# A change to a kernel

A Trainium2 kernel in Tile. Each change is traced through the code before it is run; then its result is given, and at the end why.

## The inputs

From the reference program:

~~~python
D_MODEL = 1024
BATCH = 1
SEQ = 256
DEPTH = 2
CHUNK = 64
Q_BLOCK = 128
SSD_HEADS = 8
SSD_HEAD_DIM = 64
SSD_WIDTH = SSD_HEADS * SSD_HEAD_DIM
SSD_GROUPS = 2
SSD_STATE = 128
SSD_CONV = 4
SSD_CHUNK = CHUNK
DIFF_HEADS = 4
DIFF_HEAD_DIM = 64
DIFF_V_DIM = 2 * DIFF_HEAD_DIM
DIFF_WIDTH = DIFF_HEADS * DIFF_V_DIM
ROT_DIM = DIFF_HEAD_DIM // 4
ROPE_THETA = 500000.0
MIX_WIDTH = SSD_WIDTH + DIFF_WIDTH
CONV_CH = SSD_WIDTH + 2 * SSD_GROUPS * SSD_STATE
QK_WIDTH = DIFF_HEADS * 2 * DIFF_HEAD_DIM
IN_SPLITS = (SSD_WIDTH, SSD_WIDTH + CONV_CH, SSD_WIDTH + CONV_CH + SSD_HEADS,
             SSD_WIDTH + CONV_CH + SSD_HEADS + QK_WIDTH,
             SSD_WIDTH + CONV_CH + SSD_HEADS + 2 * QK_WIDTH)
IN_COLS = SSD_WIDTH + CONV_CH + SSD_HEADS + 2 * QK_WIDTH + DIFF_WIDTH
D_FF = 2816
FFN_RES_WEIGHT = 0.5
DEEPNORM_ALPHA = (2 * DEPTH) ** 0.25
DEEPNORM_BETA = (8 * DEPTH) ** -0.25
N_SUB = 3
LN_EPS = 1e-5
~~~

The reference program's inputs, by name, type and shape:

~~~text
x: float32 [1, 256, 1024]
c: float32 [1, 1024]
positions: int32 [1, 256]
w_ada: float32 [2, 1024, 9216]
b_ada: float32 [2, 9216]
w_ffn_in: float32 [2, 2, 1024, 5632]
w_ffn_out: float32 [2, 2, 2816, 1024]
w_in: float32 [2, 1024, 3080]
conv_w: float32 [2, 4, 1024]
conv_b: float32 [2, 1024]
dt_bias: float32 [2, 8]
a_log: float32 [2, 8]
d_skip: float32 [2, 8]
ssd_norm_w: float32 [2, 512]
diff_lambda: float32 [2, 4, 64]
subln_w: float32 [2, 128]
w_out: float32 [2, 1024, 1024]
ln_g: float32 [2, 3, 1024]
ln_b: float32 [2, 3, 1024]
~~~

## The kernel

This version passes the check below. Parts that the changes do not touch are left out, as marked.

~~~python
import math
from contextlib import ExitStack
import numpy as np
import concourse.bass as bass
import concourse.tile as tile
from concourse import mybir
from concourse.masks import make_identity
# ... lines 8 to 13 stand in the diff
AX = mybir.AxisListType
PSUM = bass.MemoryType.PSUM
P = 128
D = 1024
KT = D // P
SEQ = 256
T = SEQ // P
DEPTH = 2
DFF = 2816
BC = 256
NB = DFF // BC
N_SUB = 3
ALPHA = (2 * DEPTH) ** 0.25
EPS = 1e-5
HEADS = 8
HD = 64
CHUNK = 64
# ... lines 31 to 39 stand in the diff
    ctx: ExitStack,
    tc: tile.TileContext,
    x_in: bass.AP,
    c_in: bass.AP,
    positions: bass.AP,
    w_ada: bass.AP,
    b_ada: bass.AP,
# ... lines 47 to 61 left out
):
    nc = tc.nc
    V, S, G, PE = nc.vector, nc.scalar, nc.gpsimd, nc.tensor
    cp = ctx.enter_context(tc.tile_pool(name="cp", bufs=1))
    wp = ctx.enter_context(tc.tile_pool(name="wp", bufs=NW))
    rp = ctx.enter_context(tc.tile_pool(name="rp", bufs=NRAW))
    hp = ctx.enter_context(tc.tile_pool(name="hp", bufs=NDEF + LAG))
    tp = ctx.enter_context(tc.tile_pool(name="tp", bufs=2))
    sm = ctx.enter_context(tc.tile_pool(name="sm", bufs=3))
# ... lines 71 to 73 left out
    def wtile(shape, name, dt=F32):
        return wp.tile([P] + list(shape), dt, tag="w", name=name)
    def mps(name):
        return pms.tile([P, 512], F32, tag="ms", name=name)
# ... lines 78 to 80 left out
        return pacc.tile([P, D], F32, tag="acc", name=name)
    def f(ap):
        return ap.bitcast(F32)
    def mm3(o, lh, ll, rh, rl, first, last):
        PE.matmul(o, lhsT=lh, rhs=rh, start=first, stop=False)
        PE.matmul(o, lhsT=lh, rhs=rl, start=False, stop=False)
        PE.matmul(o, lhsT=ll, rhs=rh, start=False, stop=last)
    def split(src, hi, lo):
        S.copy(hi, src)
        V.tensor_tensor(lo, src, f(hi), op=ALU.subtract)
    ident = cp.tile([P, P], F32, name="ident")
    make_identity(nc, ident)
    ones = cp.tile([P, P], F32, name="ones")
    G.memset(ones, 1.0)
    tri = cp.tile([P, P], F32, name="tri")
    G.affine_select(out=tri, in_=ones, compare_op=ALU.is_ge, fill=0.0, base=0,
                    pattern=[[1, P]], channel_multiplier=-1)
    gtm = cp.tile([P, P], F32, name="gtm")
    G.affine_select(out=gtm, in_=ones, compare_op=ALU.is_gt, fill=0.0, base=0,
                    pattern=[[-1, P]], channel_multiplier=1)
    neghalf = cp.tile([P, 16], F32, name="neghalf")
    G.memset(neghalf, -0.5)
    xs = cp.tile([P, T, D], F32, name="xs")
    uH = cp.tile([P, T, KT, P], F32R, name="uH")
    uL = cp.tile([P, T, KT, P], F32R, name="uL")
    def rstd(ms, n, name):
        r = sm.tile([P, 16], F32, tag="rs", name=name)
        G.tensor_tensor(r[:, :n], ms, neghalf[:, :n], op=ALU.pow)
        return r
    items = []
    pos = {"load": 0, "hi": 0, "lo": 0}
    raws, tiles, done = {}, {}, {}
    late = []
    def plan(kind, key, src):
# ... lines 115 to 155 stand in the diff
            k = pos["lo"]
            if k >= 2 * len(items):
# ... lines 158 to 175 stand in the diff
        upto(kind, key)
        return tiles.pop((kind, key))
    def flush():
# ... lines 179 to 184 stand in the diff
        nc.sync.dma_start(crow, c_in.rearrange("o (k p) -> (o k) p", p=P))
        brs = []
        for l in range(DEPTH):
# ... lines 188 to 199 stand in the diff
            bt = cp.tile([P, 72], F32, name=f"bcol{l}")
            V.tensor_copy(bt, pb[:, :72])
            bcol.append(bt)
    mods, gates, adas = {}, {}, {}
    def plan_ada(l, ch, q, pe=False):
        plan("adp" if pe else "ada", (l, ch, q), w_ada[l, q * 256:(q + 1) * 256, ch * D:(ch + 1) * D])
    def plan_mod(l, s):
        return [(l, 3 * s + w, q) for w in range(2) for q in range(4)]
    def plan_gate(l, s):
        return [(l, 3 * s + 2, q) for q in range(4)]
    def ada_step(key, raw, k):
        l, ch, q = key
        kt = 2 * q + k
        s, w = divmod(ch, 3)
        if kt == 0:
            adas[l, ch] = wtile([D], f"ada{l}_{ch}")
            if w == 2:
                G.memset(adas[l, ch], 0.0)
# ... lines 218 to 226 stand in the diff
    def adp_step(key, raw, k):
        l, ch, q = key
        kt = 2 * q + k
        s, w = divmod(ch, 3)
        if kt == 0:
            if (l, s) == (0, 0):
                adp[l, ch] = gps(f"adp{l}_{ch}")
            elif adp["free"] is None:
                two = aps(f"adp{l}_{ch}")
# ... lines 236 to 242 stand in the diff
            PE.matmul(pa[j:j + 1, :], lhsT=cT[:, kt:kt + 1], rhs=raw[:, h * 512:(h + 1) * 512],
                      start=(q == 0), stop=(q == 3), tile_position=(0, j))
        if kt == KT - 1:
            late.append(lambda: adp_post(l, s, w, adp.pop((l, ch))))
    def adp_post(l, s, w, pa):
        ch = 3 * s + w
        cpy = wtile([512], f"adc{l}_{ch}")
        S.copy(cpy, pa)
        if w == 2:
            adp["free"] = None
            gr = wtile([D], f"gate{l}_{s}")
# ... lines 254 to 270 stand in the diff
        if w == 0:
            mods[l, s] = sm.tile([P, 2, KT], F32, tag="mod", name=f"mod{l}_{s}", bufs=3)
        md = mods[l, s]
        bc = bcol[l][:, ch * KT:(ch + 1) * KT]
        if w == 0:
            V.tensor_tensor(md[:, 0, :], pp[:, :KT], bc, op=ALU.add)
        else:
            V.scalar_tensor_tensor(md[:, 1, :], pp[:, :KT], 1.0, bc, op0=ALU.add, op1=ALU.add)
    def ada_post(l, s, w, acc):
        ch = 3 * s + w
        if w == 2:
            gr = wtile([D], f"gate{l}_{s}")
            gates[l, s] = gr
            half = 1.0 if s == 1 else 0.5
            for h in range(2):
                pp = mps(f"pg{l}_{s}_{h}")
# ... lines 287 to 350 stand in the diff
        lb = wtile([D], f"lb{l}_{s}")
        nc.sync.dma_start(lb, ln_b[l, s].partition_broadcast(P))
        slb = sm.tile([P, 1], F32, tag="slb", name=f"slb{l}_{s}", bufs=2)
        S.activation(lb, lb, AF.Identity, accum_out=slb)
        return lg, lb, slb
    def next_sub(l, s):
        if s < N_SUB - 1:
            return l, s + 1
        return (l + 1, 0) if l < DEPTH - 1 else None
# ... lines 360 to 394 stand in the diff
            for fn in table.get(i, ()):
                fn()
        return gap
    H1 = lambda: hi(1)
    H2 = lambda: hi(2)
    ST = lambda: step(1)
    def form_a(o, t, w):
        for kt in range(KT):
            wh, wl = w[kt // 4]
            mm3(o, uH[:, t, kt, :], uL[:, t, kt, :], wh[:, kt % 4, :], wl[:, kt % 4, :], kt == 0, kt == KT - 1)
    def form_b(o, w, j):
        sl = slice(j * P, (j + 1) * P)
        for kt in range(KT):
            wh, wl = w[kt // 4]
            mm3(o, wh[:, kt % 4, sl], wl[:, kt % 4, sl], uH[:, :, kt, :], uL[:, :, kt, :], kt == 0, kt == KT - 1)
    class Ffn:
# ... lines 411 to 444 left out
        def htile(self, b):
            self.hts[b] = (hp.tile([P, 2, SEQ], F32R, tag="hH", name=f"hH{self.nm}_{b}"),
                           hp.tile([P, 2, SEQ], F32R, tag="hL", name=f"hL{self.nm}_{b}"))
        def evac(self, o, name):
            sg = tp.tile([P, BC], F32, tag="sg", name="sg" + name)
# ... lines 450 to 462 left out
        def turn_a(self, t, b):
# ... lines 464 to 467 left out
            pt = mps(f"ph{self.nm}_{t}{b}")
# ... lines 469 to 477 left out
        def out_mm(self, t, b, j, halves=(0, 1)):
# ... lines 479 to 482 left out
            hH, hL = self.hts[b]
# ... lines 484 to 493 left out
        def rest(self, nxt):
            w0 = self.mark[NA]
# ... lines 496 to 511 left out
            upto("rows", f"o{self.nm}_{0}")
# ... lines 513 to 515 left out
            rows = None
            for b in range(NA, NB):
                step(self.mark[b] - pos["lo"])
                w = self.weights(b)
# ... lines 520 to 526 stand in the diff
                    step((target - pos["lo"] + 1 - j) // (2 - j))
                    o = gps(f"ob{self.nm}_{b}{j}")
                    form_b(o[:, 0:BC], w[0], j)
                    form_b(o[:, BC:2 * BC], w[1], j)
                    self.out_both(b - 1, j)
                    hf = self.evac(o, f"b{self.nm}_{b}{j}")
                    hH, hL = self.hts[b]
                    split(hf, hH[:, j, :], hL[:, j, :])
                    flush()
# ... lines 536 to 538 left out
            for h in range(2):
                for b in range(NB - NDEF, NB):
                    for j in range(2):
                        self.out_mm(1, b, j, (h,))
            if nxt is None:
                for t in range(T):
                    finish(self.l, self.s, t, self.accs[t], rows, gaps({}))
                return
# ... lines 547 to 552 stand in the diff
    nega = cp.tile([P, DEPTH * HEADS], F32, name="nega")
    dtb = cp.tile([P, DEPTH * HEADS], F32, name="dtb")
    dsk = cp.tile([P, DEPTH * HEADS], F32, name="dsk")
    def setup_mixer():
        inv = np.float32(ROPE_THETA) ** (-np.arange(8, dtype=np.float32) * np.float32(2.0) / np.float32(16))
        posi = sm.tile([P, T], I32, tag="posi", name="posi", bufs=1)
        for t in range(T):
            nc.sync.dma_start(posi[:, t:t + 1], positions[0:1, t * P:(t + 1) * P].rearrange("o p -> p o"))
        posf = sm.tile([P, T], F32, tag="posf", name="posf", bufs=1)
        V.tensor_copy(posf, posi)
        ang = sm.tile([P, T, 8], F32, tag="ang", name="ang", bufs=1)
# ... lines 564 to 566 left out
        kk = sm.tile([P, T, 8], F32, tag="kk", name="kk", bufs=1)
        V.tensor_scalar(kk, ang, inv2pi, None, op0=ALU.mult)
        V.tensor_scalar(kk, kk, MAGIC, None, op0=ALU.add)
        V.tensor_scalar(kk, kk, MAGIC, None, op0=ALU.subtract)
        c1 = 6.28125
        c2 = float(np.float32(np.float32((2 * math.pi - c1) * 2 ** 20).astype(np.int32)) / 2 ** 20)
        c3 = 2 * math.pi - c1 - c2
# ... lines 574 to 578 left out
        S.activation(sh, ang, AF.Sin, scale=0.5)
        V.tensor_tensor(sh, sh, sh, op=ALU.mult)
# ... lines 581 to 584 left out
        lt = wtile([DEPTH * 2, 2, 64], "dl")
# ... lines 586 to 589 left out
        V.tensor_scalar(dsk, dsk, 0.5, None, op0=ALU.mult)
# ... lines 591 to 594 left out
        for l in range(DEPTH):
            li = 0.8 - 0.6 * math.exp(-0.3 * l)
            V.tensor_tensor(lam_t[:, l:l + 1], le[:, 2 * l + 1:2 * l + 2], le[:, 2 * l:2 * l + 1], op=ALU.subtract)
            V.tensor_scalar(lam_t[:, l:l + 1], lam_t[:, l:l + 1], li, None, op0=ALU.subtract)
    class Mixer:
        def __init__(self, l, ada):
            self.l, self.ada = l, ada
            self.win, self.wo2d = w_in[l], w_out[l]
            self.nm = f"x{l}"
            self.w, self.o = {}, {}
            self.qk = None
        def plan_cols(self, key, c0):
            plan("cols", key + self.nm, self.win[:, c0:c0 + BC])
        def plan(self):
# ... lines 609 to 625 stand in the diff
            o = gps(f"oqk{self.nm}_{t}{i}")
            for j in range(2):
                k = 2 * i + j
                if k not in self.w:
                    self.w[k] = take("cols", f"qk{k}{self.nm}")
                form_a(o[:, j * BC:(j + 1) * BC], t, self.w[k])
            self.o[i, t] = o
        def evac(self, i, t):
            S.copy(self.qk[i][:, t, :], self.o.pop((i, t)))
        def start(self):
            self.qk = [wtile([T, 512], f"qk{self.nm}_{i}") for i in range(2)]
            for i in range(2):
                self.proj(i, 0)
        def gap1(self):
            return {1: [H1], 2: [lambda: self.evac(0, 0)], 3: [ST], 4: [ST]}
        def rest(self, nxt):
            mixer(self, nxt)
    def mixer(mx_, nxt):
        l, qk, nm = mx_.l, mx_.qk, mx_.nm
# ... lines 645 to 670 left out
        def turn_qk(i, t):
            pt = mps(f"pqk{nm}_{i}{t}")
# ... lines 673 to 685 left out
        def xbc_evac(b):
            o = xo.pop(b)
            for j in range(2):
                ct = 2 * b + j
                oj = o[:, j * BC:(j + 1) * BC]
                ca = tp.tile([P, SEQ], F32, tag="sg", name=f"ca{nm}_{ct}")
                S.activation(ca, oj, AF.Identity, scale=cv[:, 3, ct:ct + 1], bias=cv[:, 4, ct:ct + 1])
                for sft in range(1, 4):
                    V.scalar_tensor_tensor(ca[:, sft:], oj[:, :SEQ - sft], cv[:, 3 - sft, ct:ct + 1], ca[:, sft:],
                                           op0=ALU.mult, op1=ALU.add)
                th = tp.tile([P, SEQ], F32, tag="hf", name=f"th{nm}_{ct}")
# ... lines 697 to 704 stand in the diff
        dth = sm.tile(bcs, F32, tag="dth", name="dth" + nm, bufs=1)
        def hb(row):
            return row[:, l * HEADS:(l + 1) * HEADS].unsqueeze(1).broadcast_to(bcs)
# ... lines 708 to 718 stand in the diff
            V.scalar_tensor_tensor(da, dx, -1.0, dx, op0=ALU.mult, op1=ALU.max)
            de = sx("de")
            S.activation(de, da, AF.Exp, scale=-1.0)
            return dx, de
        def dt_finish(dx, de):
            dd = sx("dd")
            V.tensor_scalar(dd, de, 2.0, None, op0=ALU.add)
# ... lines 726 to 735 left out
            V.scalar_tensor_tensor(dt, dd, 2.0, dx, op0=ALU.mult, op1=ALU.add)
            V.tensor_tensor(aa, dt, hb(nega), op=ALU.mult)
            V.tensor_scalar(dth, dt, 0.5, None, op0=ALU.mult)
        zv = {}
        def tok_mm(n, t):
            if n not in mx_.w:
                mx_.w[n] = [take("cols", f"{n}{i}{nm}") for i in range(2)]
            o = gps(f"o{n}{nm}_{t}")
            for i in range(2):
                form_a(o[:, i * BC:(i + 1) * BC], t, mx_.w[n][i])
            if t == T - 1:
# ... lines 747 to 756 stand in the diff
            if t == 0:
                sc = aps(f"sc{nm}_0").rearrange("p (j h k) -> p j h k", j=2, h=4)
                scv = [sc[:, 0], sc[:, 1]]
            else:
                scv = [aps(f"sc{nm}_1{j}").rearrange("p (h k) -> p h k", h=4) for j in range(2)]
            at[t] = scv
            for j in range(2):
                for h in range(4):
                    PE.matmul(scv[j][:, h, :], lhsT=qT[64 * j:64 * j + 64, h, t * P:(t + 1) * P],
                              rhs=kT[64 * j:64 * j + 64, h, 0:nk], start=True, stop=True)
        def softmax(t):
            nk = (t + 1) * P
            scv = at[t]
            pr = [wtile([4, nk], f"pr{nm}_{t}{j}") for j in range(2)]
            mx = sm.tile([P, 8], F32, tag="mx", name=f"mx{nm}_{t}", bufs=2)
            ssum = sm.tile([P, 8], F32, tag="ss", name=f"ss{nm}_{t}", bufs=2)
            for j in range(2):
                V.memset(scv[j][0:CHUNK, :, nk - CHUNK:nk], -1e30)
                V.tensor_reduce(mx[:, 4 * j:4 * j + 4], scv[j], axis=AX.X, op=ALU.max)
                V.tensor_scalar(mx[:, 4 * j:4 * j + 4], mx[:, 4 * j:4 * j + 4], -0.125, None, op0=ALU.mult)
                for h in range(4):
                    S.activation(pr[j][:, h, :], scv[j][:, h, :], AF.Exp, bias=mx[:, 4 * j + h:4 * j + h + 1],
                                 scale=0.125, accum_out=ssum[:, 4 * j + h:4 * j + h + 1])
            at[t] = pr, ssum
        def combine(t):
            pr, ssum = at[t]
            V.reciprocal(ssum, ssum)
            V.tensor_scalar(ssum[:, 4:8], ssum[:, 4:8], lam_t[:, l:l + 1], None, op0=ALU.mult)
            for h in range(4):
                V.tensor_scalar(pr[1][:, h, :], pr[1][:, h, :], ssum[:, 4 + h:5 + h], None, op0=ALU.mult)
                V.scalar_tensor_tensor(pr[0][:, h, :], pr[0][:, h, :], ssum[:, h:h + 1], pr[1][:, h, :],
                                       op0=ALU.mult, op1=ALU.add)
            at[t] = pr[0]
        def turn_a(t):
            aT = wtile([T, 4, P], f"aT{nm}_{t}")
            for kt in range(t + 1):
                pt = mps(f"paT{nm}_{t}{kt}")
                for h in range(4):
                    PE.transpose(pt[:, h * P:(h + 1) * P], at[t][:, h, kt * P:(kt + 1) * P], ident)
                S.copy(aT[:, kt], pt.rearrange("p (h k) -> p h k", h=4))
            at[t] = aT
        def av(t, vt):
            aT = at.pop(t)
# ... lines 800 to 808 stand in the diff
            V.tensor_scalar(so, so, 1.0 / P, EPS, op0=ALU.mult, op1=ALU.add)
            r = rstd(so, 4, f"ro{nm}_{t}")
            y = yc(t, 1)
            for h in range(4):
                V.scalar_tensor_tensor(y[:, h * P:(h + 1) * P], po[:, h * P:(h + 1) * P], r[:, h:h + 1], sbw,
                                       op0=ALU.mult, op1=ALU.mult)
        gm = None
        ecs = sm.tile([P, 16], F32, tag="ecs", name="ecs" + nm, bufs=1)
        def h3(ap):
            return ap.rearrange("p (h d) -> p h d", h=HEADS)
# ... lines 819 to 837 left out
        xk = wtile([T, 512], "xk" + nm)
        def turn_x(t):
            pt = mps(f"pxs{nm}_{t}")
# ... lines 841 to 850 left out
        def seg(t):
            am = ssd[t]
            mt = wtile([HEADS, P], f"mt{nm}_{t}")
            for g in range(2):
                ps = mps(f"pse{nm}_{t}{g}")
                for h in range(4):
                    PE.matmul(ps[:, h * P:(h + 1) * P], lhsT=am[:, 4 * g + h, :], rhs=tri, start=True, stop=True)
                S.activation(mt[:, 4 * g:4 * g + 4, :], ps.rearrange("p (h k) -> p h k", h=4), AF.Exp)
            ssd[t] = mt
        def seg_mul(t):
            mt = ssd[t]
            for g in range(2):
# ... lines 863 to 875 stand in the diff
        def y_mm(t):
            mt = ssd.pop(t)
            pd = mps(f"pd{nm}_{t}")
# ... lines 879 to 891 stand in the diff
            sy = sm.tile([P, 2], F32, tag="sy", name=f"sy{nm}_{t}")
            for g in range(2):
                gs = slice(g * 256, (g + 1) * 256)
                S.activation(zt[:, gs], yv[:, gs], AF.Square, accum_out=sy[:, g:g + 1])
            V.tensor_scalar(sy, sy, 0.25 / 256.0, EPS, op0=ALU.mult, op1=ALU.add)
            r = rstd(sy, 2, f"ry{nm}_{t}")
            y = yc(t, 0)
            for g in range(2):
                gs = slice(g * 256, (g + 1) * 256)
                V.scalar_tensor_tensor(y[:, gs], yv[:, gs], r[:, g:g + 1], snw[:, gs], op0=ALU.mult, op1=ALU.mult)
        def to_feature(t, half):
            y = yc(t, half)
            pt = mps(f"py{nm}_{t}{half}")
            for k in range(4):
                PE.transpose(pt[:, k * P:(k + 1) * P], y[:, k * P:(k + 1) * P], ident)
            split(pt.rearrange("p (k c) -> p k c", k=4), uH[:, t, 4 * half:4 * half + 4, :],
                  uL[:, t, 4 * half:4 * half + 4, :])
        wo = {}
        accs = {}
        def proj(t, half):
            if t not in accs:
                accs[t] = aps(f"acc{nm}_{t}")
            for k in range(4 * half, 4 * half + 4):
                if k // 2 not in wo:
                    wo[k // 2] = take("rows", f"w{k // 2}{nm}")
                wh, wl = wo[k // 2][k % 2]
                for h in range(2):
                    cs = slice(h * 512, (h + 1) * 512)
                    mm3(accs[t][:, cs], uH[:, t, k, :], uL[:, t, k, :], wh[:, cs], wl[:, cs],
                        half == 1 and k == 4, half == 0 and k == 3)
        def cols(n):
            upto("cols", n + nm)
        mx_.proj(0, 1)
        pcv = mps("pcv" + nm)
        PE.transpose(pcv[:, :40], cvr, ident[:40, :40])
        V.tensor_copy(cv.rearrange("p a b -> p (a b)"), pcv[:, :40])
        V.tensor_scalar(snw, snw, 0.5, None, op0=ALU.mult)
        V.tensor_scalar(sbw, sbw, 1.0 - lam_init, None, op0=ALU.mult)
        split(wdt, wdh, wdl)
# ... lines 931 to 944 stand in the diff
        xbc_mm(2)
# ... lines 946 to 1010 stand in the diff
    subs = []
# ... lines 1012 to 1019 stand in the diff
    for sub in subs:
        sub.plan()
        sub.plan_rest()
    setup_cond()
    pts = [first_stats(t) for t in range(T)]
    step(n0)
    flush()
    setup_mixer()
    hi(2)
    modulate(0, 0, 0, pts[0], gaps({}))
    subs[0].start()
# ... lines 1031 to 1036 left out
def kernel(**inputs):
# ... lines 1038 to 1044 left out
    for name in _INS:
        a = _np.ascontiguousarray(inputs[name])
        arrays[f"in_{name}_dram"] = a
        args.append(nc.dram_tensor(f"in_{name}_dram", a.shape, _mybir.dt.from_np(a.dtype), kind="ExternalInput").ap())
    for i, (shape, dtype) in enumerate(_OUTS):
        dt = _mybir.dt.from_np(_np.dtype(dtype))
        args.append(nc.dram_tensor(f"out_{i}_dram", shape, dt, kind="ExternalOutput").ap())
# ... lines 1052 to 1056 left out
~~~

## The check

Each version is built for the chip and then run in the instruction-level simulator with its race detector on. The run must end, and the outputs must be finite and agree with the reference within bounds. A version can fail by a data race, a semaphore race, a deadlock, NaN or inf, wrong values, a read of memory that it has not written, or a refusal by the build. The simulator fills memory that was never written with NaN and refuses most reads of bytes that still belong to an earlier tile. Tile gives a tile its slot at its first write; tiles of one tag take their slots in the order in which the code first writes them, while other ready work may be reordered; a deadlock over slots is found when the kernel is built.

## Change 1, to the kernel above

~~~diff
--- before.py
+++ after.py
@@ -8,6 +8,7 @@
 from concourse._compat import with_exitstack
 F32 = mybir.dt.float32
 F32R = mybir.dt.float32r
+BF16 = mybir.dt.bfloat16
 I32 = mybir.dt.int32
 AF = mybir.ActivationFunctionType
 ALU = mybir.AluOpType
@@ -31,9 +32,12 @@
 ROPE_THETA = 500000.0
 Z0, X0, DT0, Q0, K0, V0 = 0, 512, 1536, 1544, 2056, 2568
 NA = 2
-NDEF = 3
-NW = 26
-NRAW = 4
+NDEF = 4
+NW = 27
+NRAW = 8
+AHEAD = 8
+DIRECT = False
+PRE = 4
 LAG = 1
 @with_exitstack
 def kernel_body(
@@ -115,41 +119,41 @@
         done[kind, key] = 2 * len(items) + 2
         items.append((kind, key, src))
     def issue_loads(upto):
-        while pos["load"] < min(upto, len(items)):
-            kind, key, src = items[pos["load"]]
-            shape = [P, KT, BC] if kind == "cols" else [P, 2, D]
-            raw = rp.tile(shape, F32, tag="raw", name=f"raw_{key}")
-            nc.sync.dma_start(raw, src.rearrange("(k p) c -> p k c", p=P))
-            raws[pos["load"]] = raw
+        while pos["load"] < min(upto, 2 * len(items)):
+            n = pos["load"]
+            i, h = divmod(n, 2)
+            kind, key, src = items[i]
+            half = src.rearrange("(h k p) c -> h p k c", h=2, p=P)[h]
+            raw = rp.tile([P, 4, BC] if kind == "cols" else [P, 1, D], F32, tag="raw", name=f"raw_{key}_{h}")
+            nc.sync.dma_start(raw, half)
+            raws[n] = raw if kind == "cols" else raw[:, 0, :]
             pos["load"] += 1
+    sel4 = cp.tile([P, 4], F32, name="sel4")
+    G.affine_select(out=sel4, in_=ones[:, 0:4], compare_op=ALU.is_equal, fill=0.0, base=0,
+                    pattern=[[-32, 4]], channel_multiplier=1)
+    sel2 = cp.tile([P, 2], F32, name="sel2")
+    G.tensor_tensor(sel2, sel4[:, 0:2], sel4[:, 2:4], op=ALU.add)
     sel = []
     for h in range(2):
         sl = cp.tile([P, P], F32, name=f"sel{h}")
-        G.memset(sl, 0.0)
-        G.memset(sl[32 * h:32 * h + 2, :], 1.0)
-        G.memset(sl[64 + 32 * h:65 + 32 * h, :], 1.0)
+        V.tensor_scalar(sl, ones, sel2[:, h:h + 1], None, op0=ALU.mult)
         sel.append(sl)
-    def raw_half(n):
-        i, h = divmod(n, 2)
-        kind = items[i][0]
-        return raws[i][:, 4 * h:4 * h + 4, :] if kind == "cols" else raws[i][:, h, :]
     def hi_step():
         n = pos["hi"]
         i, h = divmod(n, 2)
         kind, key, _ = items[i]
         if kind in ("ada", "adp"):
             return False
-        issue_loads(i + 1)
-        shape = [4, BC] if kind == "cols" else [D]
-        hi = wtile(shape, f"h{key}_{h}", F32R)
-        lo = wtile(shape, f"l{key}_{h}", F32R)
-        tiles.setdefault((kind, key), []).append((hi, lo))
-        S.copy(hi, raw_half(n))
+        issue_loads(n + 1)
+        ht = wtile([4, BC] if kind == "cols" else [D], f"h{key}_{h}", F32R)
+        lt = wtile([4, BC] if kind == "cols" else [D], f"l{key}_{h}", F32R)
+        tiles.setdefault((kind, key), []).append((ht, lt))
+        keep(S.copy(ht, raws[n]), "a")
         pos["hi"] += 1
         return True
     def hi(n):
         for _ in range(n):
-            if pos["hi"] >= 2 * len(items) or pos["hi"] >= 2 * pos["load"] or not hi_step():
+            if pos["hi"] >= 2 * len(items) or pos["hi"] >= pos["load"] or not hi_step():
                 return
     def step(n=1):
         for _ in range(n):
@@ -158,18 +162,27 @@
                 return
             i, h = divmod(k, 2)
             kind, key, _ = items[i]
-            issue_loads(i + 1)
+            issue_loads(k + 1)
             if kind in ("ada", "adp"):
                 pos["hi"] = max(pos["hi"], k + 1)
-                (ada_step if kind == "ada" else adp_step)(key, raw_half(k), h)
+                (ada_step if kind == "ada" else adp_step)(key, raws.pop(k), h)
             else:
                 if pos["hi"] <= k:
                     hi_step()
                 ht, lt = tiles[kind, key][h]
-                V.tensor_tensor(lt, raw_half(k), f(ht), op=ALU.subtract)
+                keep(V.tensor_tensor(lt, raws.pop(k), f(ht), op=ALU.subtract), "v")
             pos["lo"] += 1
-            if h == 1:
-                issue_loads(i + 1 + NRAW)
+            issue_loads(k + 1 + AHEAD)
+    behind = {}
+    def mark(v=None, a=None):
+        if v is not None:
+            behind["v"] = v.ins.name
+        if a is not None:
+            behind["a"] = a.ins.name
+    def keep(ins, e):
+        if e in behind:
+            tc.add_manual_dep(ins.ins, behind[e], mybir.DependencyInfo(
+                mybir.DependencyClass.NoSync, mybir.DependencyReason.DATA), reason="order of issue")
     def upto(kind, key):
         step(done[kind, key] - pos["lo"])
     def take(kind, key):
@@ -179,6 +192,7 @@
         while late:
             late.pop(0)()
     cT = cp.tile([P, KT], F32, name="cT")
+    cw = cp.tile([P, KT, 32], F32, name="cw")
     bcol = []
     def setup_cond():
         crow = tp.tile([KT, P], F32, tag="row8", name="crow", bufs=1)
@@ -188,12 +202,13 @@
             br = tp.tile([72, P], F32, tag=f"brow{l}", name=f"br{l}", bufs=1)
             brs.append(br)
             nc.sync.dma_start(br, b_ada[l].rearrange("(r p) -> r p", p=P))
-        for t in range(T):
-            nc.sync.dma_start(xs[:, t, :], x_in[0, t * P:(t + 1) * P, :])
-        issue_loads(NRAW)
+        nc.sync.dma_start(xs[:, 0, :], x_in[0, 0:P, :])
+        issue_loads(AHEAD)
+        nc.sync.dma_start(xs[:, 1, :], x_in[0, P:2 * P, :])
         pc = mps("pc")
         PE.transpose(pc[:, :KT], crow, ident[:KT, :KT])
         S.activation(cT, pc[:, :KT], AF.Silu)
+        V.tensor_copy(cw, cT.unsqueeze(2).broadcast_to([P, KT, 32]))
         for l in range(DEPTH):
             pb = mps(f"pb{l}")
             PE.transpose(pb[:, :72], brs[l], ident[:72, :72])
@@ -218,9 +233,9 @@
                 nc.sync.dma_start(adas[l, ch][0:1, :], b_ada[l, ch * D:(ch + 1) * D].unsqueeze(0))
         acc = adas[l, ch]
         if kt == 0 and w < 2:
-            V.tensor_scalar(acc, raw, cT[:, 0:1], None, op0=ALU.mult)
+            keep(V.tensor_scalar(acc, raw, cT[:, 0:1], None, op0=ALU.mult), "v")
         else:
-            V.scalar_tensor_tensor(acc, raw, cT[:, kt:kt + 1], acc, op0=ALU.mult, op1=ALU.add)
+            keep(V.scalar_tensor_tensor(acc, raw, cT[:, kt:kt + 1], acc, op0=ALU.mult, op1=ALU.add), "v")
         if kt == KT - 1:
             late.append(lambda: ada_post(l, s, w, adas.pop((l, ch))))
     adp = {"free": None}
@@ -236,7 +251,12 @@
                 adp[l, ch], adp["free"] = two[:, 0:512], two[:, 512:1024]
             else:
                 adp[l, ch], adp["free"] = adp["free"], None
-            V.memset(adp[l, ch], 0.0)
+            if w == 2:
+                gb = hp.tile([33, 512], F32, tag="hL", name=f"gb{l}_{ch}")
+                adp["bias"] = gb
+                for h in range(2):
+                    c0 = ch * D + h * 512
+                    nc.sync.dma_start(gb[32 * h:32 * h + 1, :], b_ada[l, c0:c0 + 512].unsqueeze(0))
         pa = adp[l, ch]
         for h in range(2):
             j = 32 * (2 * k + h)
@@ -254,17 +274,15 @@
             gates[l, s] = gr
             half = 1.0 if s == 1 else 0.5
             for h in range(2):
-                c0 = ch * D + h * 512
-                nc.sync.dma_start(cpy[32 * h + 1:32 * h + 2, :], b_ada[l, c0:c0 + 512].unsqueeze(0))
-            for h in range(2):
                 pp = mps(f"pg{l}_{s}_{h}")
-                PE.matmul(pp, lhsT=sel[h], rhs=cpy, start=True, stop=True)
+                PE.matmul(pp, lhsT=sel[h], rhs=cpy, start=True, stop=False)
+                PE.matmul(pp, lhsT=ones[32 * h:32 * h + 1, :], rhs=adp["bias"][32 * h:32 * h + 1, :],
+                          start=False, stop=True)
                 V.tensor_scalar(gr[:, h * 512:(h + 1) * 512], pp, 1.0, half, op0=ALU.add, op1=ALU.mult)
             return
         pp = mps(f"pm{l}_{ch}")
-        for k in range(KT):
-            PE.matmul(pp[:, k:k + 1], lhsT=cpy[:, (k % 4) * P:(k % 4 + 1) * P], rhs=sel[k // 4][:, 0:1],
-                      start=True, stop=True)
+        for k in range(4):
+            PE.matmul(pp[:, k:8:4], lhsT=cpy[:, k * P:(k + 1) * P], rhs=sel2, start=True, stop=True)
         mod_cols(l, s, w, pp)
     def mod_cols(l, s, w, pp):
         ch = 3 * s + w
@@ -287,64 +305,80 @@
                 PE.matmul(pp, lhsT=ones, rhs=acc[:, h * 512:(h + 1) * 512], start=True, stop=True)
                 V.tensor_scalar(gr[:, h * 512:(h + 1) * 512], pp, 1.0, half, op0=ALU.add, op1=ALU.mult)
             return
+        pr = mps(f"pr{l}_{ch}")
+        for j in range(4):
+            PE.matmul(pr[32 * j:32 * j + 32, 0:256], lhsT=ones[:, 0:32], rhs=acc[:, j * 256:(j + 1) * 256],
+                      start=True, stop=True, tile_position=(0, 32 * j))
+        cpy = wtile([256], f"adc{l}_{ch}")
+        S.copy(cpy, pr[:, 0:256])
         pp = mps(f"pm{l}_{ch}")
-        for k in range(KT):
-            PE.matmul(pp[:, k:k + 1], lhsT=acc[:, k * P:(k + 1) * P], rhs=ones[:, 0:1], start=True, stop=True)
+        for k in range(2):
+            PE.matmul(pp[:, k:8:2], lhsT=cpy[:, k * P:(k + 1) * P], rhs=sel4, start=True, stop=True)
         mod_cols(l, s, w, pp)
     HALF = (slice(0, 512), slice(512, 1024))
-    def add2(a2, name):
-        nm_ = sm.tile([P, 1], F32, tag="nm", name="nm" + name)
-        V.tensor_scalar(nm_, a2[:, 0:1], a2[:, 1:2], -1.0 / D, op0=ALU.add, op1=ALU.mult)
-        return nm_
-    def sum_sq(src, nmean, junk, name):
+    junk = cp.tile([P, 512], BF16, name="junk")
+    def neg_mean(total, name, other=None):
+        m = sm.tile([P, 2], F32, tag="nm", name="nm" + name)
+        if other is None:
+            V.tensor_scalar(m[:, 0:1], total, -1.0 / (32 * D), None, op0=ALU.mult)
+        else:
+            V.tensor_scalar(m[:, 0:1], total, other, -1.0 / (32 * D), op0=ALU.add, op1=ALU.mult)
+        V.tensor_scalar(m[:, 1:2], m[:, 0:1], 32.0, None, op0=ALU.mult)
+        return m
+    def sum_sq(src, m, name):
         ss = sm.tile([P, 2], F32, tag="css", name="ss" + name)
         for h in range(2):
-            S.activation(junk[:, HALF[h]], src[:, HALF[h]], AF.Square, bias=nmean, accum_out=ss[:, h:h + 1])
+            mark(a=S.activation(junk, src[:, HALF[h]], AF.Square, bias=m[:, 0:1], scale=1.0 / 32,
+                                accum_out=ss[:, h:h + 1]))
         return ss
     def rstd_of(ss, name):
-        ve = sm.tile([P, 2], F32, tag="ve", name="ve" + name)
-        V.tensor_scalar(ve[:, 0:1], ss[:, 0:1], ss[:, 1:2], 1.0 / D, op0=ALU.add, op1=ALU.mult)
-        V.tensor_scalar(ve[:, 1:2], ve[:, 0:1], EPS, None, op0=ALU.add)
-        return rstd(ve[:, 1:2], 1, "r" + name)
-    def standardise(l, s, t, nmean, ss, gap, turn):
+        ve = sm.tile([P, 1], F32, tag="ve", name="ve" + name)
+        V.tensor_scalar(ve, ss[:, 0:1], ss[:, 1:2], EPS, op0=ALU.add, op1=ALU.add)
+        return rstd(ve, 1, "r" + name)
+    def standardise(l, s, t, m, ss, gap, turn):
         nm = f"m{l}_{s}_{t}"
         r = rstd_of(ss, nm)
         gap(3)
-        xn = wtile([D], "xn" + nm)
         pts = []
         for h in range(2):
-            V.tensor_scalar(xn[:, HALF[h]], xs[:, t, HALF[h]], nmean[:, 0:1], r[:, 0:1], op0=ALU.add, op1=ALU.mult)
+            xn = tp.tile([P, 512], F32, tag="u", name=f"xn{nm}_{h}")
+            mark(V.tensor_scalar(xn, xs[:, t, HALF[h]], m[:, 1:2], r[:, 0:1], op0=ALU.add, op1=ALU.mult))
             pt = turn(h)
             pts.append(pt)
             for k in range(4):
-                kk = 4 * h + k
-                PE.transpose(pt[:, k * P:(k + 1) * P], xn[:, kk * P:(kk + 1) * P], ident)
-        gap(4)
+                PE.transpose(pt[:, k * P:(k + 1) * P], xn[:, k * P:(k + 1) * P], ident)
         return pts
     def modulate(l, s, t, pts, gap):
         md = mods[l, s]
         nm = f"m{l}_{s}_{t}"
+        gap(4)
         for h in range(2):
             u = tp.tile([P, 4, P], F32, tag="u", name=f"u{nm}_{h}")
+            uh, ul = uH[:, t, 4 * h:4 * h + 4, :], uL[:, t, 4 * h:4 * h + 4, :]
             for k in range(4):
                 kk = 4 * h + k
                 src = pts[h][:, k * P:(k + 1) * P]
-                if k < 2:
-                    S.activation(u[:, k, :], src, AF.Identity, bias=md[:, 0, kk:kk + 1], scale=md[:, 1, kk:kk + 1])
-                else:
+                if DIRECT or k < 2:
+                    i = S.activation(uh[:, k, :] if DIRECT else u[:, k, :], src, AF.Identity,
+                                     bias=md[:, 0, kk:kk + 1], scale=md[:, 1, kk:kk + 1])
+                    if DIRECT:
+                        mark(a=i)
+                if DIRECT or k >= 2:
                     V.tensor_scalar(u[:, k, :], src, md[:, 1, kk:kk + 1], md[:, 0, kk:kk + 1],
                                     op0=ALU.mult, op1=ALU.add)
-            split(u, uH[:, t, 4 * h:4 * h + 4, :], uL[:, t, 4 * h:4 * h + 4, :])
+            if not DIRECT:
+                mark(a=S.copy(uh, u))
+            mark(V.tensor_tensor(ul, u, f(uh), op=ALU.subtract))
             gap(5 + h)
     def first_stats(t):
         nm = f"i{t}"
         s1 = sm.tile([P, 2], F32, tag="s1", name="s1" + nm)
         for h in range(2):
             V.tensor_reduce(s1[:, h:h + 1], xs[:, t, HALF[h]], axis=AX.X, op=ALU.add)
-        nmean = add2(s1, nm)
+        m = neg_mean(s1[:, 0:1], nm, s1[:, 1:2])
         two = aps("pt" + nm)
-        ss = sum_sq(xs[:, t, :], nmean, two, nm)
-        return standardise(0, 0, t, nmean, ss, gaps({}), lambda h: two[:, HALF[h]])
+        ss = sum_sq(xs[:, t, :], m, nm)
+        return standardise(0, 0, t, m, ss, gaps({}), lambda h: two[:, HALF[h]])
     def ln_rows(l, s):
         lg = wtile([D], f"lg{l}_{s}")
         nc.sync.dma_start(lg, ln_g[l, s].partition_broadcast(P))
@@ -360,35 +394,34 @@
     def finish(l, s, t, acc, rows, gap):
         lg, lb, slb = rows
         nm = f"p{l}_{s}_{t}"
-        fg = wtile([D], "fg" + nm)
+        x = xs[:, t, :]
         gap(0)
         s1 = sm.tile([P, 2], F32, tag="s1", name="s1" + nm)
         for h in range(2):
             hs = HALF[h]
-            V.tensor_tensor(fg[:, hs], acc[:, hs], gates[l, s][:, hs], op=ALU.mult)
-            V.scalar_tensor_tensor(fg[:, hs], xs[:, t, hs], ALPHA, fg[:, hs], op0=ALU.mult, op1=ALU.add,
-                                   accum_out=s1[:, h:h + 1])
-        nmean = add2(s1, nm)
-        ss = sum_sq(fg, nmean, acc, nm)
+            V.tensor_tensor(acc[:, hs], acc[:, hs], gates[l, s][:, hs], op=ALU.mult)
+            mark(V.scalar_tensor_tensor(x[:, hs], x[:, hs], ALPHA, acc[:, hs], op0=ALU.mult, op1=ALU.add,
+                                        accum_out=s1[:, h:h + 1]))
+        m = neg_mean(s1[:, 0:1], nm, s1[:, 1:2])
+        ss = sum_sq(x, m, nm)
         sq = sm.tile([P, 1], F32, tag="sq1", name="sq" + nm)
-        V.scalar_tensor_tensor(fg, fg, nmean[:, 0:1], lg, op0=ALU.add, op1=ALU.mult, accum_out=sq)
+        mark(V.scalar_tensor_tensor(acc, x, m[:, 1:2], lg, op0=ALU.add, op1=ALU.mult, accum_out=sq))
         r = rstd_of(ss, nm)
         gap(1)
         nx = next_sub(l, s)
         if nx is None:
             for hs in HALF:
-                V.scalar_tensor_tensor(xs[:, t, hs], fg[:, hs], r[:, 0:1], lb[:, hs], op0=ALU.mult, op1=ALU.add)
-                nc.sync.dma_start(out[0, t * P:(t + 1) * P, hs], xs[:, t, hs])
+                V.scalar_tensor_tensor(x[:, hs], acc[:, hs], r[:, 0:1], lb[:, hs], op0=ALU.mult, op1=ALU.add)
+                nc.sync.dma_start(out[0, t * P:(t + 1) * P, hs], x[:, hs])
             return
-        n2 = sm.tile([P, 2], F32, tag="n2", name="n2" + nm)
-        V.tensor_scalar(n2[:, 0:1], sq, r[:, 0:1], slb[:, 0:1], op0=ALU.mult, op1=ALU.add)
-        V.tensor_scalar(n2[:, 1:2], n2[:, 0:1], -1.0 / D, None, op0=ALU.mult)
+        n2 = sm.tile([P, 1], F32, tag="n2", name="n2" + nm)
+        V.tensor_scalar(n2, sq, r[:, 0:1], slb[:, 0:1], op0=ALU.mult, op1=ALU.add)
+        m = neg_mean(n2, "q" + nm)
         for hs in HALF:
-            V.scalar_tensor_tensor(xs[:, t, hs], fg[:, hs], r[:, 0:1], lb[:, hs], op0=ALU.mult, op1=ALU.add)
-        nmean = n2[:, 1:2]
-        ss = sum_sq(xs[:, t, :], nmean, acc, "q" + nm)
+            mark(V.scalar_tensor_tensor(x[:, hs], acc[:, hs], r[:, 0:1], lb[:, hs], op0=ALU.mult, op1=ALU.add))
+        ss = sum_sq(x, m, "q" + nm)
         gap(2)
-        pts = standardise(nx[0], nx[1], t, nmean, ss, gap, lambda h: mps(f"pt{nm}_{h}"))
+        pts = standardise(nx[0], nx[1], t, m, ss, gap, lambda h: mps(f"pt{nm}_{h}"))
         modulate(nx[0], nx[1], t, pts, gap)
     def gaps(table):
         def gap(i):
@@ -520,7 +553,7 @@
                 self.htile(b)
                 if b == NB - 1:
                     rows = ln_rows(self.l, self.s)
-                    target = done["rows", f"o{self.nm}_{b}"] + (4 if nxt else 0)
+                    target = done["rows", f"o{self.nm}_{b}"] + (PRE if nxt else 0)
                 else:
                     target = self.mark[b + 1]
                 for j in range(2):
@@ -547,6 +580,8 @@
             finish(self.l, self.s, 0, self.accs[0], rows, gaps({0: [H2], 1: [H1], 2: [ST], 3: [ST], 4: [ST], 5: [ST]}))
             nxt.start()
             finish(self.l, self.s, 1, self.accs[1], rows, gaps(nxt.gap1()))
+    fold = cp.tile([16, HEADS], F32, name="fold")
+    V.tensor_tensor(fold, ident[0:16, 0:8], ident[0:16, 8:16], op=ALU.add)
     inv2pi = 1.0 / (2.0 * math.pi)
     cs_t = cp.tile([P, T, 2, 8], F32, name="cs_t")
     lam_t = cp.tile([P, DEPTH], F32, name="lam_t")
@@ -609,17 +644,13 @@
             for i, c0 in enumerate((Q0, Q0 + BC, K0, K0 + BC)):
                 self.plan_cols(f"qk{i}", c0)
         def plan_rest(self):
-            early, ada = self.ada
-            for n, b in enumerate((2, 3, 0, 1)):
+            for b in (2, 3, 0, 1):
                 self.plan_cols(f"c{b}", X0 + b * BC)
-                for a in early[2 * n:2 * n + 2]:
-                    plan_ada(*a, pe=True)
-            for i in range(2):
-                self.plan_cols(f"v{i}", V0 + i * BC)
-            for a in ada:
+            for n in "vz":
+                for i in range(2):
+                    self.plan_cols(f"{n}{i}", (V0 if n == "v" else Z0) + i * BC)
+            for a in self.ada:
                 plan_ada(*a, pe=True)
-            for i in range(2):
-                self.plan_cols(f"z{i}", Z0 + i * BC)
             for q in (2, 3, 0, 1):
                 plan("rows", f"w{q}{self.nm}", self.wo2d[q * 256:(q + 1) * 256, :])
         def proj(self, i, t):
@@ -697,8 +728,8 @@
                 S.activation(th, ca, AF.Tanh, scale=0.5)
                 dst = (xcx if ct < 4 else xcb)[:, ct % 4, :]
                 V.scalar_tensor_tensor(dst, th, 1.0, ca, op0=ALU.add, op1=ALU.mult)
-        wdh = sm.tile([P, KT, HEADS], F32R, tag="wdh", name="wdh" + nm, bufs=1)
-        wdl = sm.tile([P, KT, HEADS], F32R, tag="wdl", name="wdl" + nm, bufs=1)
+        wdc = sm.tile([P, KT, 2 * HEADS], F32R, tag="wdc", name="wdc" + nm, bufs=1)
+        wdh, wdl = wdc[:, :, 0:HEADS], wdc[:, :, HEADS:2 * HEADS]
         bcs = [P, T, HEADS]
         dt = sm.tile(bcs, F32, tag="dt", name="dt" + nm, bufs=1)
         aa = sm.tile(bcs, F32, tag="aa", name="aa" + nm, bufs=1)
@@ -708,11 +739,15 @@
         def sx(name):
             return sm.tile(bcs, F32, tag="sx", name=name + nm, bufs=6)
         def dt_mm():
+            pf_ = mps("pdf" + nm)
+            for kt in range(KT):
+                PE.matmul(pf_[0:16, 0:SEQ], lhsT=wdc[:, kt, :], rhs=uH[:, :, kt, :], start=(kt == 0), stop=False)
+                PE.matmul(pf_[0:8, 0:SEQ], lhsT=wdh[:, kt, :], rhs=uL[:, :, kt, :], start=False, stop=(kt == KT - 1))
+            df = tp.tile([16, SEQ], F32, tag="sg", name="df" + nm)
+            S.copy(df, pf_[0:16, 0:SEQ])
             pdt = mps("pdt" + nm)
             for t in range(T):
-                for kt in range(KT):
-                    mm3(pdt[:, t * 8:(t + 1) * 8], uH[:, t, kt, :], uL[:, t, kt, :], wdh[:, kt, :], wdl[:, kt, :],
-                        kt == 0, kt == KT - 1)
+                PE.matmul(pdt[:, t * 8:(t + 1) * 8], lhsT=df[:, t * P:(t + 1) * P], rhs=fold, start=True, stop=True)
             dx = sx("dx")
             V.tensor_tensor(dx, pdt[:, :16].rearrange("p (t h) -> p t h", t=T), hb(dtb), op=ALU.add)
             da = sx("da")
@@ -747,10 +782,14 @@
                 del mx_.w[n]
             zv[n, t] = o
         ycat = {}
+        def kept(i, name):
+            return hp.tile([P, 512], F32, tag="hL" if i else "hH", name=name + nm)
+        def brief(name):
+            return tp.tile([P, 512], F32, tag="u", name=name + nm)
         def yc(t, half):
-            if t not in ycat:
-                ycat[t] = wtile([2, 512], f"yc{nm}_{t}")
-            return ycat[t][:, half, :]
+            if (t, half) not in ycat:
+                ycat[t, half] = kept(half, f"yc{t}{half}")
+            return ycat[t, half]
         at = {}
         def scores_mm(t):
             nk = (t + 1) * P
@@ -800,9 +839,9 @@
             po = mps(f"po{nm}_{t}")
             for h in range(4):
                 for kt in range(t + 1):
-                    PE.matmul(po[:, h * P:(h + 1) * P], lhsT=aT[:, kt, h, :], rhs=vt[:, kt, h * P:(h + 1) * P],
+                    PE.matmul(po[:, h * P:(h + 1) * P], lhsT=aT[:, kt, h, :], rhs=vt[kt][:, h * P:(h + 1) * P],
                               start=(kt == 0), stop=(kt == t))
-            sq = wtile([512], f"sqo{nm}_{t}")
+            sq = brief(f"sqo{t}")
             so = sm.tile([P, 4], F32, tag="so", name=f"so{nm}_{t}")
             for h in range(4):
                 S.activation(sq[:, h * P:(h + 1) * P], po[:, h * P:(h + 1) * P], AF.Square, accum_out=so[:, h:h + 1])
@@ -863,13 +902,13 @@
                 mg = mt[:, 4 * g:4 * g + 4, :]
                 V.tensor_tensor(mg, mg, gm[:, g, t, :].unsqueeze(1).broadcast_to([P, 4, P]), op=ALU.mult)
         def carry():
-            xe = wtile([512], "xe" + nm)
+            xe = brief("xe")
             V.tensor_tensor(h3(xe), h3(xd[:, 0, :]), hbc(ecs[:, 0:8]), op=ALU.mult)
             pf = mps("pf" + nm)
             for g in range(2):
                 PE.matmul(pf[:, g * 256:(g + 1) * 256], lhsT=gm[:, g, 2, :], rhs=xe[:, g * 256:(g + 1) * 256],
                           start=True, stop=True)
-            yo = wtile([512], "yo" + nm)
+            yo = brief("yo")
             V.tensor_tensor(h3(yo), h3(pf), hbc(ecs[:, 8:16]), op=ALU.mult)
             V.tensor_tensor(xk[:, 1, :], xk[:, 1, :], yo, op=ALU.add)
         yvt = []
@@ -879,13 +918,12 @@
             for h in range(HEADS):
                 PE.matmul(pd[:, h * HD:(h + 1) * HD], lhsT=mt[:, h, :], rhs=xd[:, t, h * HD:(h + 1) * HD],
                           start=True, stop=True)
-            if not yvt:
-                yvt.append(wtile([T, 512], "yv" + nm))
-            V.tensor_tensor(yvt[0][:, t, :], pd, xk[:, t, :], op=ALU.add)
+            yvt.append(kept(t, f"yv{t}"))
+            V.tensor_tensor(yvt[t], pd, xk[:, t, :], op=ALU.add)
         def gate_z(t):
             o = zv.pop(("z", t))
-            yv = yvt[0][:, t, :]
-            zt = wtile([512], f"zt{nm}_{t}")
+            yv = yvt[t]
+            zt = brief(f"zt{t}")
             S.activation(zt, o, AF.Tanh, scale=0.5)
             V.scalar_tensor_tensor(zt, zt, 1.0, o, op0=ALU.add, op1=ALU.mult)
             V.tensor_tensor(yv, yv, zt, op=ALU.mult)
@@ -931,14 +969,14 @@
         rope(0, 0)
         mx_.evac(1, 0)
         turn_qk(0, 0)
-        cols("c2")
+        step(2)
         rope(1, 0)
         mx_.proj(1, 1)
         mx_.w = {}
         turn_qk(1, 0)
         mx_.evac(0, 1)
         rope(0, 1)
-        cols("c3")
+        step(2)
         dtp = dt_mm()
         mx_.evac(1, 1)
         rope(1, 1)
@@ -946,65 +984,68 @@
         turn_qk(0, 1)
         turn_qk(1, 1)
         dt_finish(*dtp)
-        cols("c0")
+        step(2)
         xbc_evac(2)
         scores_mm(0)
         xbc_mm(3)
         softmax(0)
-        cols("c1")
+        step(2)
         xbc_evac(3)
+        scores_mm(1)
         xbc_mm(0)
         cums()
-        cols("v0")
-        flush()
+        softmax(1)
+        step(2)
         xbc_evac(0)
-        scores_mm(1)
         gm = gram()
         xbc_mm(1)
-        softmax(1)
         seg_pre(0)
         combine(0)
-        cols("v1")
+        step(2)
         xbc_evac(1)
         turn_a(0)
         seg(0)
         tok_mm("v", 0)
-        vt = wtile([T, 512], "vt" + nm)
+        vt = [kept(t, f"vt{t}") for t in range(T)]
         seg_pre(1)
         seg_mul(0)
+        step(2)
         combine(1)
-        S.copy(vt[:, 0, :], zv.pop(("v", 0)))
+        S.copy(vt[0], zv.pop(("v", 0)))
         turn_x(0)
+        step(2)
         turn_x(1)
         seg(1)
         y_mm(0)
         tok_mm("v", 1)
-        cols("z0")
         seg_mul(1)
+        cols("z1")
         turn_a(1)
-        S.copy(vt[:, 1, :], zv.pop(("v", 1)))
+        S.copy(vt[1], zv.pop(("v", 1)))
         av(0, vt)
+        tok_mm("z", 0)
         carry()
-        cols("z1")
         y_mm(1)
-        tok_mm("z", 0)
+        upto("rows", f"w2{nm}")
         flush()
         av(1, vt)
         gate_z(0)
         to_feature(0, 1)
-        upto("rows", f"w2{nm}")
+        upto("rows", f"w3{nm}")
         tok_mm("z", 1)
+        to_feature(0, 0)
+        upto("rows", f"w0{nm}")
+        proj(0, 1)
+        upto("rows", f"w1{nm}")
+        proj(0, 0)
+        rows = ln_rows(l, s)
+        gate_z(1)
         to_feature(1, 1)
-        upto("rows", f"w3{nm}")
-        gate_z(1)
-        proj(0, 1)
-        to_feature(0, 0)
-        rows = ln_rows(l, s)
-        proj(0, 0)
         to_feature(1, 0)
         proj(1, 1)
         proj(1, 0)
         step(4)
+        flush()
         finish(l, s, 0, accs[0], rows, gaps({0: [H2], 1: [H1], 2: [ST], 3: [ST], 4: [ST], 5: [ST]}))
         nxt.start()
         finish(l, s, 1, accs[1], rows, gaps(nxt.gap1()))
@@ -1012,8 +1053,9 @@
     for l in range(DEPTH):
         m = [plan_mod(l, s) for s in range(N_SUB)]
         g = [plan_gate(l, s) for s in range(N_SUB)]
-        after = plan_mod(l + 1, 0) if l + 1 < DEPTH else []
-        subs += [Ffn(l, 0, m[1] + g[0]), Mixer(l, (m[2], g[1])), Ffn(l, 2, g[2] + after)]
+        last = l + 1 == DEPTH
+        subs += [Ffn(l, 0, m[1] + (g[0] + m[2] if l == 0 else m[2])), Mixer(l, g[1]),
+                 Ffn(l, 2, g[2] + ([] if last else plan_mod(l + 1, 0) + plan_gate(l + 1, 0)))]
     for a in plan_mod(0, 0):
         plan_ada(*a, pe=True)
     n0 = 2 * len(items)
~~~

### Trace

1. The diff, hunk by hunk.
 - Constants: BF16 is added; NDEF 4, NW 27, NRAW 8, AHEAD 8, DIRECT False, PRE 4.
 - Loader: raw tiles become half items, `[P, 4, BC]` or `[P, 1, D]`, in tag "raw". `sel4`, `sel2` and `sel[h]` are rebuilt. `keep`/`mark` add ordering edges.
 - Setup: `cw` [P, KT, 32] is filled from `cT`; loads of `xs` are interleaved.
 - `ada_step`: only `keep` is added.
 - `adp_step`: the memset of `adp[l, ch]` goes; a bias tile `gb` [33, 512] in tag "hL" appears for gates.
 - `adp_post`: the gate bias becomes a K=1 matmul; columns come from four N=2 matmuls on `sel2`.
 - `ada_post`: four row strips of `pr`, a copy, then `sel4`.
 - Layer norm: means are scaled by 1/32, `junk` is BF16, `xn` moves to tag "u", and `finish` works in `acc` and `xs`.
 - Ffn: the target uses `PRE`. `fold` [16, 8] is added.
 - Mixer: plan order, `wdc`, `dt_mm`, `kept`/`brief` tiles, and the order of the steps.
 - Subs: the ada lists move.

2. Loader indices. For "cols", 1024 rows divide as h=2, k=4, p=128. For two-chunk items, 256 rows divide as h=2, k=1, p=128, and `raw[:, 0, :]` is [P, 1024]. Initial loads are n = 0..7. After step 0, `issue_loads(9)` writes n = 8, the ninth tile in 8 slots, whose predecessor 0 was popped and consumed by that same step. In the middle, step 100 calls `issue_loads(109)`, so 101..108 are live: eight. At the end `min(upto, 2 * len(items))` caps it. `hi_step` reads `raws[n]` before `step` pops it. The counts fit.

3. Are `keep` and `behind` defined before use? They are closures in the same function, called only from `step` and `hi_step`, which first run after `setup_cond()`. With `behind` empty, `keep` does nothing. The edges name earlier traced instructions, so they add no backward edge.

4. Selectors. `affine_select` over `ones[:, 0:4]` keeps p - 32m == 0, so `sel4[p, m]` is 1 at p = 32m only. `sel2` column 0 is 1 at p = 0 and 64, column 1 at p = 32 and 96. The old `sel[h]` also had row 32h+1 for the bias; the new K=1 matmul from `ones[32 * h:32 * h + 1, :]` and `adp["bias"]` replaces that row. The two bias operands start on the same partition. Every row other than 0, 32, 64, 96 has selector weight 0.0.

5. Who writes the accumulator now that `V.memset(adp[l, ch], 0.0)` is removed? The hunk at old line 236 covers seven old lines, ending with `j = 32 * (2 * k + h)`. The next line, printed in the kernel and in no hunk, stands: `PE.matmul(pa[j:j + 1, :], lhsT=cT[:, kt:kt + 1], rhs=raw[...], start=(q == 0), stop=(q == 3), tile_position=(0, j))`. Question: was it widened to 32 rows with `cw`? `cw` appears in the diff only at its allocation and its `V.tensor_copy`. No printed line reads it, and the matmul still has M = 1.

6. By hand, ch = 0, l = 0, s = 0. q=0, k=0: j = 0 and 32. q=0, k=1: j = 64 and 96. q=1..3 repeat the same four rows and accumulate; start at q==0 is in four different quadrants, so no group clears another. After kt = 7, partitions 0, 32, 64 and 96 of the 512 columns are written. Partitions 1..31, 33..63, 65..95 and 97..127 are not. The Trainium skill's PSUM page says a matmul sets written bits across the quadrant but leaves inactive partitions' data untouched, so the bits do not supply data.

7. Reader. `adp_post` does `S.copy(cpy, pa)` with `pa` the full tile and `cpy` a [P, 512] tile, all 128 partitions. The one printed filler of the other 124 rows was the removed memset. Can zero weights hide this? `PE.matmul(pp[:, k:8:4], lhsT=cpy[:, ...], rhs=sel2, ...)` contracts over all 128 partitions, and 0.0 times NaN is NaN, so it cannot.

8. Is this path reached? `plan_ada(*a, pe=True)` runs for all of `plan_mod(0, 0)`, then `step(n0)` processes them, and `flush()` runs `adp_post`. The first tile is `gps("adp0_0")`, written only by the matmuls. The body of `gps` is left out, so whether its slot was fresh is not seen, but the unwritten rows are either never written or an earlier tile's. Those of a later `(l, s)` split `aps` tiles, whose banks earlier held `pt` data. The read is met on every schedule.

9. Remaining places. `pr` in `ada_post` writes 4 x 32 rows by 256 columns with M = 32, so its copy `pr[:, 0:256]` is fully covered, in contrast to step 6. `dt_mm`: the 16-row matmul starts at kt = 0, and the 8-row ones add `wdh` with `uL`; `fold` sums rows h and h+8, which gives the three products.

10. `kept` tiles: tag "hH" gets yc00, yc10, yv0, vt0 and tag "hL" gets yc01, yc11, yv1, vt1, against 5 slots each, with one over for `gb`. `[P, 512]` F32 is 2 KiB, equal to `[P, 2, SEQ]`. The stretch of Ffn that shares "hL" with `gb` is partly left out, so its slots are not settled here.

11. Layer norm scaling: (x/32 - mean/32) squared, summed over 1024, is the variance, since 32² = D; `neg_mean` holds -mean/32 and -mean. `ss` is F32 although `junk` is BF16. The algebra holds.

12. Ranking. The certain fault is the unwritten rows read by `S.copy(cpy, pa)` at the first `flush()`, before any mixer or Ffn work. The NaN that would follow in the modulation comes after that read. The forecast is a read of unwritten memory, with NaN the next most likely label.

Verdict before the run: it reads memory that it has not written, or goes out of bounds (chance of passing: 4 in 100).

### Result

The version read memory that it had not written, or went out of bounds.

~~~text
RuntimeError: Attempt to read data for psum tensor adp0_0_204 (id: 6) accessed memory that's partially uninitialized
~~~

## Trying a fix

Steps 5 to 7 found this: `adp0_0_204` is the tile `adp0_0` of `adp_step`, partially uninitialized when `S.copy(cpy, pa)` reads it. The repair must write all 128 rows; widening the matmul to the unused `cw` does so, without restoring the removed memset.

~~~diff
--- before.py
+++ after.py
@@ -261,5 +261,5 @@
         for h in range(2):
             j = 32 * (2 * k + h)
-            PE.matmul(pa[j:j + 1, :], lhsT=cT[:, kt:kt + 1], rhs=raw[:, h * 512:(h + 1) * 512],
+            PE.matmul(pa[j:j + 32, :], lhsT=cw[:, kt, :], rhs=raw[:, h * 512:(h + 1) * 512],
                       start=(q == 0), stop=(q == 3), tile_position=(0, j))
         if kt == KT - 1:
~~~

Offsets 0, 32, 64 and 96 with 32 rows each cover the 128 partitions, and each quadrant starts its own group at `q == 0`. The extra rows are finite copies of the strip, which `sel2` and `sel[h]` weight with zero. No tile is added. What remains is a fault hidden behind the first read: the mixed 16-row and 8-row group in `dt_mm`. This risk looks moderate. Chance of passing: 85 in 100.

The patched version passed the check.

The patched version passed the check, in the simulator and not on a chip, so four strips of 32 rows cover the tile and the risk of the forecast, the group in `dt_mm`, did not stop the run. The patch cures the fault, keeps the memset removed and gives up no part of the change. The try says that a repair must write all 128 rows of the tile, which is too strict: copying only the four written rows into a zeroed `cpy` would also avoid the unwritten read. The like strips in `ada_post` already write 32 rows each. No run tested another hunk alone.

## Why change 1 failed

The rule that decides is the checker's: every byte that a copy such as `S.copy(cpy, pa)` reads must have been written, and a zero weight downstream does not excuse the read. The PSUM page of the Trainium skill adds that a matmul leaves the data of a quadrant's inactive partitions untouched. Before the change, `V.memset(adp[l, ch], 0.0)` filled those rows.

On a chip (not run) the rows would hold whatever PSUM held before. Finite leftovers vanish under the zero weights, while NaN or inf would spread through the contraction, so harm depends on that content.

The trace in hindsight. The forecast was right, and by the real cause; steps 5 to 7 decided it. The counts that hold on recounting include `issue_loads(109)` at step 100, which leaves 101 to 108, eight tiles, and four `kept` tiles per tag against 5 slots. One detail of step 3 is false: `keep` is also called directly in `ada_step`, which `step` calls; the step's conclusion stands.

Step 8 left open whether the bytes were fresh, since the body of `gps` is left out; the message settles that part of the tile counted as never written. Step 10 rested on left-out Ffn lines for the "hL" slots, and the patched version, which keeps those tiles, built and ran. No second fault showed.

To carry over. When a change deletes a memset of a PSUM tile, list the rows that the remaining matmuls write and compare them with the rows of the copy that evacuates it; zero weights downstream do not make an unwritten row safe to read.
